# A change to a kernel

A Trainium2 kernel in raw Bass. Each change is traced through the code before it is run; then its result is given, and at the end why.

## The inputs

From the reference program:

~~~python
D_MODEL = 1024
BATCH = 1
SEQ = 256
DEPTH = 2
DEC_BATCH = 8
DEC_SEQ = 4
PAST_LEN = 2048
PAGE_SIZE = 128
D_A = 3 * D_MODEL // 8
A_HEADS = 4
A_HEAD_DIM = D_A // A_HEADS
CHUNK = 128
D_B = 3 * D_MODEL // 8
POOL_WINDOWS = (2, 4, 8, 16)
N_POOL_GROUPS = len(POOL_WINDOWS)
POOL_GD = D_B // N_POOL_GROUPS
MAX_WINDOW = max(POOL_WINDOWS)
POOL_BUF = MAX_WINDOW - 1
D_X = D_MODEL - D_A - D_B
X_HEADS = 4
X_HEAD_DIM = D_X // X_HEADS
N_MEM = 256
D_IN = 2 * D_A + D_B + D_X
D_FF = ((8 * D_MODEL // 3) + 255) // 256 * 256
N_EXPERTS = 8
TOP_K = 2
D_FF_E = 7 * D_MODEL // 2
N_DENSE = (DEPTH + 1) // 2
N_MOE = DEPTH // 2
EPS = 1e-6
kernel_name = "hybrid_gmlp_pool_memxattn_decode_step"
_drawn_inputs = setup_inputs
def setup_inputs(seed: int = 0) -> dict:
    key = jax.random.key(seed)
    ks = iter(jax.random.split(key, 32))
    f32 = jnp.float32
    def nrm(shape, scale):
        return jax.random.normal(next(ks), shape, f32) * scale
    def gain(shape):
        return 1.0 + 0.05 * jax.random.normal(next(ks), shape, f32)
    return {
        "x_prompt": nrm((BATCH, SEQ, D_MODEL), 1.0),
        "x_sample": nrm((DEC_BATCH, DEC_SEQ, D_MODEL), 1.0),
        "mem_prompt": nrm((BATCH, N_MEM, D_MODEL), 1.0),
        "state_pool": nrm((DEPTH, DEC_BATCH, POOL_BUF, D_B), 1.0),
        "cache_mem_k": nrm((DEPTH, DEC_BATCH, N_MEM, X_HEADS, X_HEAD_DIM), 1.0),
        "cache_mem_v": nrm((DEPTH, DEC_BATCH, N_MEM, X_HEADS, X_HEAD_DIM), 1.0),
        "g_mix_norm": gain((DEPTH, D_MODEL)),
        "w_in": nrm((DEPTH, D_MODEL, D_IN), D_MODEL ** -0.5),
        "g_v": gain((DEPTH, D_A)),
        "w_spatial": nrm((DEPTH, A_HEADS, CHUNK, CHUNK), 0.5 * CHUNK ** -0.5),
        "b_spatial": gain((DEPTH, A_HEADS, CHUNK)),
        "w_pool": nrm((DEPTH, N_POOL_GROUPS, POOL_GD, POOL_GD), POOL_GD ** -0.5),
        "s_pool": gain((DEPTH, D_B)),
        "g_mem": gain((DEPTH, D_MODEL)),
        "w_mem_kv": nrm((DEPTH, D_MODEL, 2 * D_X), D_MODEL ** -0.5),
        "g_group": gain((DEPTH, D_MODEL)),
        "w_out": nrm((DEPTH, D_MODEL, D_MODEL), D_MODEL ** -0.5),
        "g_ffn_norm": gain((DEPTH, D_MODEL)),
        "w_dense_gate": nrm((N_DENSE, D_MODEL, D_FF), D_MODEL ** -0.5),
        "w_dense_up": nrm((N_DENSE, D_MODEL, D_FF), D_MODEL ** -0.5),
        "w_dense_down": nrm((N_DENSE, D_FF, D_MODEL), D_FF ** -0.5),
        "w_router": nrm((N_MOE, D_MODEL, N_EXPERTS), D_MODEL ** -0.5),
        "w_moe_gate": nrm((N_MOE, N_EXPERTS, D_MODEL, D_FF_E), D_MODEL ** -0.5),
        "w_moe_up": nrm((N_MOE, N_EXPERTS, D_MODEL, D_FF_E), D_MODEL ** -0.5),
        "w_moe_down": nrm((N_MOE, N_EXPERTS, D_FF_E, D_MODEL), D_FF_E ** -0.5),
        "g_final": gain((D_MODEL,)),
    }
def setup_inputs(seed=0):
    import zlib
    import numpy as np
    out = dict(_drawn_inputs(seed))
    spreads = {}
    factors = {}
    for name, (base, spread) in spreads.items():
        noise = np.random.default_rng([zlib.crc32(name.encode()), seed]).standard_normal(out[name].shape)
        drawn = base * np.exp(spread * noise) if base else spread * noise
        out[name] = __import__('jax').numpy.asarray(drawn.astype(out[name].dtype))
    for name, factor in factors.items():
        out[name] = (out[name] * factor).astype(out[name].dtype)
    return out
~~~

## The kernel

This version passes the check below. Parts that the changes do not touch are left out, as marked.

~~~python
from contextlib import ExitStack
import concourse.bass as bass
import concourse.mybir as mybir
import numpy as np
D, SEQ, DEPTH, NREQ, REQT = 1024, 256, 2, 8, 4
DA = DB = 384
DX, HEADS, HD, NMEM = 256, 4, 64, 256
AH, AHD = 4, 96
WINDOWS, GD, PBUF = (2, 4, 8, 16), 96, 15
FF, NE, FFE = 2816, 8, 3584
EPS = 1e-6
P = 128
KD = D // P
NS = NREQ * REQT
NT = SEQ + NS
ROWS = (P, P, NS)
CW = 2048
RAWS, SPL = 6, 3
KV_CH, Q_CH, CK_CH, UV_CH, CV_CH, WO_CH = 2, 1, 2, 5, 2, 4
MIX_CH = Q_CH + CK_CH + UV_CH + CV_CH + WO_CH
# ... lines 21 to 24 left out
C_UP = DEPTH * KV_CH + MIX_CH
C_DOWN = C_UP + UP_CH
C_MIX1 = C_DOWN + DOWN_CH
C_MOE = C_MIX1 + MIX_CH
# ... lines 29 to 35 left out
FAR = 8192.0
# ... lines 37 to 42 left out
NORMS = 7
N_MEM, N_MIX, N_V, N_A, N_B, N_O, N_FFN = range(NORMS)
# ... lines 45 to 47 left out
def _columns():
    at, n = {}, 0
    for name, width in (("ident", P), ("gains", DEPTH * 4 * KD),
                        ("pool0", 4 * SEQ), ("pool1", 4 * P), ("pool_s", 4 * NS), ("pool_st", 4 * NS),
                        ("bias", DEPTH * 2 * AH), ("fold", HEADS * NS),
                        ("before", P), ("ones", P), ("slots", P), ("router", KD * NE)):
# ... lines 54 to 60 left out
G_MEM, G_MIX, G_GROUP, G_FFN = range(4)
def build(nc, io):
    F, FR, I32 = mybir.dt.float32, mybir.dt.float32r, mybir.dt.int32
    ACT, ALU, AX = mybir.ActivationFunctionType, mybir.AluOpType, mybir.AxisListType
    ctx = ExitStack()
    with ctx:
        sb = lambda n, s, d=F: ctx.enter_context(nc.sbuf_tensor(n, s, d))
        sem = lambda n: ctx.enter_context(nc.semaphore(n))
        raw = sb("raw", [P, RAWS, CW])
        whi = sb("whi", [P, SPL, CW], FR)
        wlo = sb("wlo", [P, SPL, CW], FR)
        const = sb("const", [P, N_CONST])
        ss = sb("ss", [P, NORMS, 3])
# ... lines 74 to 81 stand in the diff
        y_slots = nc.dram_tensor("y_slots", [Y_ROWS + P, D], F, kind="Internal").ap()
        def phase():
            return ExitStack()
        early = phase()
        ph = lambda n, s, d=F: early.enter_context(nc.sbuf_tensor(n, s, d))
        xT = ph("xT", [P, KD, NT])
        hT_hi = ph("hT_hi", [P, KD, NT], FR)
        hT_lo = ph("hT_lo", [P, KD, NT], FR)
# ... lines 90 to 94 left out
        with phase() as second_half:
            ph = lambda n, s, d=F: second_half.enter_context(nc.sbuf_tensor(n, s, d))
# ... lines 97 to 101 left out
        with phase() as room:
            ph = lambda n, s, d=F: room.enter_context(nc.sbuf_tensor(n, s, d))
            qs_hi = ph("qs_hi", [P, 2, NREQ * DIAG], FR)
            qs_lo = ph("qs_lo", [P, 2, NREQ * DIAG], FR)
# ... lines 106 to 117 left out
        sPT = [t[:, :, :].rearrange("p k t -> p (k t)") for t in (hT_hi, hT_lo)]
# ... lines 119 to 122 left out
        xg = stage[:, :, :].rearrange("p a b -> p (a b)").rearrange("p (k t) -> p k t", k=KD)
        prob = xn[:, :, :].rearrange("p a b -> p (a b)")[:, 0:8 * NMEM].rearrange("p (g m) -> p g m", g=8)
        with phase() as room:
            ph = lambda n, s, d=F: room.enter_context(nc.sbuf_tensor(n, s, d))
            HT = ph("HT", [P, NF, 2, NT], FR)
# ... lines 128 to 130 left out
        with phase() as room:
            ph = lambda n, s, d=F: room.enter_context(nc.sbuf_tensor(n, s, d))
            gT_hi = ph("gT_hi", [P, 2, KD, P], FR)
            gT_lo = ph("gT_lo", [P, 2, KD, P], FR)
# ... lines 135 to 137 left out
            eT_hi = ph("eT_hi", [P, 2, 2, P], FR)
            eT_lo = ph("eT_lo", [P, 2, 2, P], FR)
            with phase() as last_half:
                ph2 = lambda n, s, d=F: last_half.enter_context(nc.sbuf_tensor(n, s, d))
                got = ph2("got", [P, 3, D])
            y_rows = ph("y_rows", [P, D])
            y_hi = ph("y_hi", [P, D], FR)
            y_lo = ph("y_lo", [P, D], FR)
            sel = ph("sel", [P, 3, P])
# ... lines 147 to 153 stand in the diff
            left = ph("left", [P, 3, NE])
            mask = ph("mask", [P, 4, NE])
            expo = ph("expo", [P, 3, NE])
            gden = ph("gden", [P, 3])
            gate = ph("gate", [P, 3, NE])
            posm = ph("posm", [P, 3, NE])
# ... lines 160 to 180 left out
        bank = [ctx.enter_context(nc.psum_tensor(f"bank{i}", [P, 512], F)) for i in range(8)]
# ... lines 182 to 184 left out
        ident = C("ident")
# ... lines 186 to 193 left out
        before, ones, slots = C("before"), C("ones"), C("slots")
        router = C("router").rearrange("p (k e) -> p k e", k=KD)
# ... lines 196 to 205 left out
        hi_ready, lo_ready, chunk_used = sem("hi_ready"), sem("lo_ready"), sem("chunk_used")
# ... lines 207 to 214 left out
        x_turned, xT_ok, hx_hi, hx_lo = sem("x_turned"), sem("xT_ok"), sem("hx_hi"), sem("hx_lo")
        sq_out, ssum_out, ss_done, ms_out = sem("sq_out"), sem("ssum_out"), sem("ss_done"), sem("ms_out")
        diag_out, rB_done, rB_out = sem("diag_out"), sem("rB_done"), sem("rB_out")
        act_chain, dve_chain, pool_chain = sem("act_chain"), sem("dve_chain"), sem("pool_chain")
        S = {n: sem(n) for n in (
            "kv_out", "q_out", "qs_out", "kT_done", "kT_out", "sc_done", "max_out", "exp_done", "smax_out",
# ... lines 221 to 227 stand in the diff
            "to_row_out", "from_row_out", "got_added", "zero_set", "left_hi", "left_lo", "xn_blank", "xg_out", "xm_blank", "xm_turned", "ticked", "settled")}
        zero_filled, x_spread, rows_in, y_saved, got_in = (
            sem(n) for n in ("zero_filled", "x_spread", "rows_in", "y_saved", "got_in"))
        stored, final_stored = sem("stored"), sem("final_stored")
        block = ctx.enter_context(nc.Block())
        def fill(eng, rows, n):
            blank = zero.rearrange("p (a d) -> p a d", a=1)
            eng.dma_start(rows.rearrange("r (b d) -> (r b) d", b=4).rearrange("(p a) d -> p a d", p=P),
                          blank.to_broadcast([P, n // 32, D // 4])).then_inc(zero_filled, 16)
# ... lines 237 to 244 stand in the diff
            c, row = c
            if not (isinstance(c, int) and c < RAWS):
                sp.wait_ge(lo_ready, c - RAWS + 1)
            sp.dma_start(raw[:, slot, :], io["stream"][bass.ds(row * P, P), :]).then_inc(raw_full[slot], 16)
        def split_hi(act, c, lap, slot):
            act.wait_ge(raw_full[slot], 16 * lap + 16)
            if not (isinstance(c, int) and c < SPL):
                act.wait_ge(chunk_used, c - SPL + 1)
            nc.scalar.activation(whi[:, slot % SPL, :], raw[:, slot, :], ACT.Copy).then_inc(hi_ready, 1)
        def split_lo(dve, c, slot):
            dve.wait_ge(hi_ready, c + 1)
            nc.vector.tensor_tensor(wlo[:, slot % SPL, :], raw[:, slot, :], whi[:, slot % SPL, :].bitcast(F),
                                    ALU.subtract).then_inc(lo_ready, 1)
        def hi_static(act, *cs):
            for c in cs:
                split_hi(act, c, c // RAWS, c % RAWS)
        def lo_static(dve, *cs):
            for c in cs:
                split_lo(dve, c, c % RAWS)
        def mm3(out, a_hi, a_lo, b_hi, b_lo, start, stop, **kw):
            nc.tensor.matmul(out, a_hi, b_hi, start=start, stop=False, **kw)
            nc.tensor.matmul(out, a_hi, b_lo, start=False, stop=False, **kw)
            return nc.tensor.matmul(out, a_lo, b_hi, start=False, stop=stop, **kw)
# ... lines 268 to 279 left out
        def times(l, ffn):
            return KD * (2 * l + ffn)
        @block.sync
        def _(sp):
# ... lines 284 to 322 left out
            for t in range(3):
                out = io["y_prompt"][t * P:(t + 1) * P, :] if t < 2 else io["y_sample"]
                sp.wait_ge(S["fin_out"], t + 1)
                sp.dma_start(out, xm[0:ROWS[t], t, :]).then_inc(final_stored, 16)
# ... lines 327 to 329 left out
        def _(pool):
            n_chain = [0]
            def link(ins):
                n_chain[0] += 1
                ins.then_inc(pool_chain, 1)
                pool.wait_ge(pool_chain, n_chain[0])
# ... lines 336 to 343 left out
            def power_of_x(u, n):
                for k in range(KD):
                    if u == 1 and k == KD - 1:
                        pool.wait_ge(chunk_used, C_DOWN + DOWN_CH - 1)
# ... lines 348 to 353 left out
                pool.wait_ge(ms_out, u + 1)
# ... lines 355 to 365 left out
            pool.wait_ge(chunk_used, DEPTH * KV_CH)
            zero_pair(qs)
            for l in range(DEPTH):
# ... lines 369 to 391 left out
                pool.wait_ge(chunk_used, C_LAYER[l] + 10)
# ... lines 393 to 399 left out
                if l == 0:
                    pool.wait_ge(S["zero_set"], 2)
                    for n in range(FILLS - 2):
                        pool.wait_ge(chunk_used, C_UP + 1 + n)
# ... lines 404 to 407 left out
            pool.wait_ge(S["xm_out"], 6)
# ... lines 409 to 436 left out
        def _(act):
            n_chain = [0]
            def link(ins):
                n_chain[0] += 1
                ins.then_inc(act_chain, 1)
                act.wait_ge(act_chain, n_chain[0])
# ... lines 443 to 461 left out
            def hi_of_x(l, which, *blocks):
                for k in blocks:
                    nc.scalar.activation(hT_hi[:, k, :], xT[:, k, :], ACT.Copy,
                                         scale=gains[:, l, which, k:k + 1]).then_inc(hx_hi, 1)
            def with_gain(k):
                nc.scalar.activation(xg[:, k, :], xT[:, k, :], ACT.Copy, scale=gains[:, 1, G_FFN, k:k + 1])\
                    .then_inc(S["xg_out"], 1)
            def square_of_x(u, k):
                if k == 0 and u:
                    act.wait_ge(ss_done, u)
                if k == 0:
                    act.wait_ge(S["zero_set"], 2)
                if k > 2:
                    act.wait_ge(ssum_out, (KD - 1) * u + k - 2)
                nc.scalar.activation(sq[:, k % 2, :] if k else ssum[:, 0:NT], xT[:, k, :], ACT.Square).then_inc(sq_out, 1)
            def keep_kv(l):
                act.wait_ge(rstd_ok, 1)
                act.wait_ge(chunk_used, KV_CH * (l + 1))
# ... lines 480 to 508 left out
            for l in range(DEPTH):
# ... lines 510 to 522 left out
                for t in range(3):
                    act.wait_ge(S["v_done"], 3 * l + t + 1)
                    act.wait_ge(rstd_ok, rstd_event(l, E_MIX))
                    last = nc.scalar.activation(vg[0:ROWS[t], t, :], bank[t][0:ROWS[t], 0:DA], ACT.Gelu_apprx_tanh,
                                                scale=rstd[0:ROWS[t], N_MIX, t:t + 1])
# ... lines 528 to 530 left out
                hi_static(act, c0 + 8, c0 + 9)
                act.wait_ge(chunk_used, c0 + 10)
                for t in range(3):
                    last = nc.scalar.activation(ug[0:ROWS[t], t, :], bank[t][0:ROWS[t], 0:DA], ACT.Gelu_apprx_tanh,
                                                scale=rstd[0:ROWS[t], N_MIX, t:t + 1])
                last.then_inc(S["ug_out"], 1)
                hi_static(act, c0 + 10, c0 + 11, c0 + 12)
# ... lines 538 to 549 left out
                act.wait_ge(chunk_used, c0 + 12)
                nc.scalar.activation(os_rows[:, :], bank[6][:, 0:DX], ACT.Copy, scale=rden[:, 8:9])\
                    .then_inc(S["os_rows_out"], 1)
                hi_static(act, c0 + 13)
                turn_hi(l, (2, 3))
                act.wait_ge(S["os_done"], l + 1)
                nc.scalar.activation(ob[0:NS, 2, :], bank[7][0:NS, 0:DX], ACT.Copy).then_inc(S["o_out"], 1)
                act.wait_ge(S["o_out"], l + 1)
                sum_squares(ob, N_O, (2,))
                turn_hi(l, (4, 5))
# ... lines 560 to 588 stand in the diff
                    def silu(f, j):
                        act.wait_ge(S["gp_out"], f + 1)
                        nc.scalar.activation(gs[:, j % 2, :], gs[:, j % 2, :], ACT.Silu).then_inc(S["silu_out"], 1)
                    with nc.scalar.Fori(0, NF // RAWS) as i:
                        for j in range(RAWS):
                            silu(RAWS * i + j, j)
                            at = C_UP + 3 + j
                            split_hi(act, C_UP + 3 + RAWS * i + j, i + at // RAWS, at % RAWS)
                    for f in range(NF // RAWS * RAWS, NF):
                        silu(f, f)
                        hi_static(act, C_UP + 3 + f)
                    for m in range(KD // 2):
                        hi_static(act, C_DOWN + 3 * m + 3)
                        for j in (2 * m, 2 * m + 1):
                            act.wait_ge(S["x_dense"], j + 3)
                            hi_of_x(1, G_MIX, j)
                            square_of_x(1, j)
                            if j % 2 == 0 or m < 3:
                                hi_static(act, C_DOWN + 3 * m + 4 + j % 2)
            act.wait_ge(stored, 16 * (MEM_STORES + LAYER_STORES * DEPTH))
            act.wait_ge(rstd_ok, rstd_event(1, E_FFN))
            for t in range(3):
                if t == 2:
                    act.wait_ge(S["xm_blank"], 1)
                for n in range(2):
                    act.wait_ge(S["xm_turned"], 2 * t + n + 1)
                    nc.scalar.activation(xm[0:ROWS[t], t, n * 512:(n + 1) * 512], bank[ROW_BANKS[2 * t + n]][0:ROWS[t], :],
                                         ACT.Copy, scale=rstd[0:ROWS[t], N_FFN, t:t + 1]).then_inc(S["xm_out"], 1)
            for t in range(3):
                for n in range(2):
                    act.wait_ge(S["rows_turned"], 2 * t + n + 1)
                    nc.scalar.activation(x[0:ROWS[t], t, n * 512:(n + 1) * 512], bank[ROW_BANKS[2 * t + n]][0:ROWS[t], :],
                                         ACT.Copy).then_inc(S["x_rows_out"], 1)
            act.wait_ge(S["rounds_ok"], 1)
            n_rounds = nc.scalar.value_load(rounds[0:1, 0:1], min_val=1, max_val=MAX_ROUNDS)
            with nc.scalar.Fori(0, n_rounds) as r:
# ... lines 625 to 638 left out
                def silu_of(cb, s, extra=0):
                    act.wait_ge(chunk_used, cb + 3 * s - 1 + RAWS * extra)
# ... lines 641 to 645 left out
                def y_left_of(w, cb):
                    act.wait_ge(chunk_used, cb + EXP_CH)
# ... lines 648 to 663 left out
                def expert(e, j, last):
# ... lines 665 to 674 left out
                    if last:
# ... lines 676 to 679 left out
                        act.wait_ge(chunk_used, cb + EXP_CH - 2)
# ... lines 681 to 702 left out
                with nc.scalar.Fori(nc.scalar.snap((1 >> r) * 2), 3) as m:
                    act.wait_ge(chunk_used, cb + (m - 2) - SPL + 1)
# ... lines 705 to 713 left out
                act.wait_ge(chunk_used, cb)
# ... lines 715 to 725 left out
        def _(dve):
            V = nc.vector
            n_chain = [0]
            def link(ins):
                n_chain[0] += 1
                ins.then_inc(dve_chain, 1)
                dve.wait_ge(dve_chain, n_chain[0])
# ... lines 733 to 739 left out
            def turn_lo(l, blocks=range(KD)):
                for k in blocks:
                    dve.wait_ge(turned_hi, KD * l + k + 1)
                    V.scalar_tensor_tensor(out=hT_lo[:, k, :], in0=bank[TURN_BANKS[k % 3]][:, 0:NT],
                                           scalar=gains[:, l, G_GROUP, k:k + 1], in1=hT_hi[:, k, :].bitcast(F),
                                           op0=ALU.mult, op1=ALU.subtract).then_inc(turned_lo, 1)
            def mem_lo_of(l, blocks=range(KD)):
                for k in blocks:
                    dve.wait_ge(mem_hi, KD * l + k + 1)
                    V.scalar_tensor_tensor(out=(hM[1] if l else hT_lo)[:, k, 0:NMEM],
                                           in0=xT[:, k, 0:NMEM], scalar=gains[:, l, G_MEM, k:k + 1],
                                           in1=(hM[0] if l else hT_hi)[:, k, 0:NMEM].bitcast(F),
                                           op0=ALU.mult, op1=ALU.subtract).then_inc(mem_lo, 1)
            def lo_of_x(l, which, *blocks):
                for k in blocks:
                    dve.wait_ge(hx_hi, times(l, which == G_FFN) + k + 1)
                    V.scalar_tensor_tensor(out=hT_lo[:, k, :], in0=xT[:, k, :], scalar=gains[:, l, which, k:k + 1],
                                           in1=hT_hi[:, k, :].bitcast(F), op0=ALU.mult, op1=ALU.subtract).then_inc(hx_lo, 1)
            def mean_of_x(u, n, b):
                dve.wait_ge(ss_done, u + 1)
                V.tensor_scalar(ms[:, n, :], bank[b][:, 0:6].rearrange("p (t a) -> p t a", a=2)[:, :, 0], 1.0 / D, EPS,
                                ALU.mult, ALU.add).then_inc(ms_out, 1)
            def spread_rstd(l, e, n):
                dve.wait_ge(rstd_ok, rstd_event(l, e))
                for t in range(3):
                    last = V.tensor_scalar(diag[:, t * P:t * P + ROWS[t]], ident[:, 0:ROWS[t]], rstd[:, n, t:t + 1], None,
# ... lines 766 to 775 left out
            V.tensor_tensor(wlo[:, 0, 0:CW // 2], raw[:, 0, 0:CW // 2], whi[:, 0, 0:CW // 2].bitcast(F), ALU.subtract)\
# ... lines 777 to 779 left out
            V.tensor_tensor(wlo[:, 0, CW // 2:], raw[:, 0, CW // 2:], whi[:, 0, CW // 2:].bitcast(F), ALU.subtract)\
                .then_inc(lo_ready, 1)
            mem_lo_of(0, (4, 5, 6, 7))
            lo_static(dve, 1)
            mem_lo_of(1)
            lo_static(dve, 2, 3)
            spread_rstd(0, E_MIX, N_MIX)
            for k in range(KD + 1):
# ... lines 788 to 790 left out
                if k:
                    lo_of_x(0, G_MIX, k - 1)
                if k == 1:
                    lo_static(dve, 4)
                if k == 4:
                    keep_rB(1, 4)
            lo_static(dve, 5)
            for l in range(DEPTH):
                c0 = C_LAYER[l]
# ... lines 800 to 807 stand in the diff
                dve.wait_ge(chunk_used, c0 + 3)
                dve.wait_ge(rB_out, 2 * l + 1)
                for f in range(2):
                    V.scalar_tensor_tensor(out=qT[:, f, :], in0=bank[4 + f][:, 0:NT], scalar=HD ** -0.5,
# ... lines 812 to 822 left out
                link(last)
                for f, p in halves:
                    last = V.tensor_tensor(own(qs[1], f, p), sample_q(f, p), own(qs[0], f, p).bitcast(F), ALU.subtract)
                last.then_inc(S["qs_out"], 1)
                lo_static(dve, c0 + 4)
                for n, i in enumerate((2, 3, 0, 1)):
                    dve.wait_ge(S["sc_done"], 4 * l + n + 1)
                    link(V.reduce_max(mx[:, 2 * i:2 * i + 2], bank[4 + i][:, :].rearrange("p (g m) -> p g m", g=2), AX.X))
                    V.tensor_scalar(nmx[:, 2 * i:2 * i + 2], mx[:, 2 * i:2 * i + 2], -1.0, None, ALU.mult)\
                        .then_inc(S["max_out"], 1)
                    if n == 1:
                        lo_static(dve, c0 + 5)
                lo_static(dve, c0 + 6)
                dve.wait_ge(chunk_used, c0 + 5)
                link(V.reduce_max(mx[:, 8:9], bank[3][:, 0:NMEM], AX.X))
                V.tensor_scalar(nmx[:, 8:9], mx[:, 8:9], -1.0, None, ALU.mult).then_inc(S["smax_out"], 1)
                lo_static(dve, c0 + 7)
                dve.wait_ge(S["sexp_done"], l + 1)
                link(V.reciprocal(rden[:, :], den[:, :]))
                lo_static(dve, c0 + 8, c0 + 9)
# ... lines 843 to 875 left out
                for t in range(3):
                    dve.wait_ge(S["mix_done"], 3 * l + t + 1)
                    r = ROWS[t]
# ... lines 879 to 885 left out
                for t in range(3):
                    r = ROWS[t]
# ... lines 888 to 895 left out
                lo_static(dve, c0 + 13)
# ... lines 897 to 899 left out
                lo_static(dve, c0 + 14)
                turn_lo(l, (7,))
                lo_static(dve, c0 + 15)
                def mixed(k):
                    if k == 0:
                        dve.wait_ge(chunk_used, c0 + 14)
                    if k >= 4:
                        dve.wait_ge(S["block_done"], 4 * l + k - 3)
                    V.tensor_tensor(xT[:, k, :], xT[:, k, :], bank[(2, 3, 4, 5, 6, 7, 0, 1)[k]][:, 0:NT], ALU.add)\
                        .then_inc(S["x_mixed"], 1)
                    dve.wait_ge(S["x_mixed"], KD * l + k + 1)
# ... lines 911 to 923 stand in the diff
                    spread_rstd(0, E_FFN, N_FFN)
                    keep_rB(2, 1)
                    dve.wait_ge(stored, 16 * (MEM_STORES + LAYER_STORES))
                    dve.wait_ge(rB_out, 2)
                    def hidden(f, j, split):
                        dve.wait_ge(chunk_used, C_UP + 1 + f)
# ... lines 930 to 938 left out
                        V.tensor_tensor(rows[:, bass.ds(f * 2 * NT + NT, NT)], us[:, j % 2, :], hi.bitcast(F), ALU.subtract)\
                            .then_inc(S["H_out"], 1)
                        split()
                    dve.sem_inc(S["x_dense"], 2)
                    with V.Fori(0, NF // RAWS) as i:
                        for j in range(RAWS):
                            hidden(RAWS * i + j, j, lambda: split_lo(dve, C_UP + 3 + RAWS * i + j, (C_UP + 3 + j) % RAWS))
                    for f in range(NF // RAWS * RAWS, NF):
                        hidden(f, f, lambda: lo_static(dve, C_UP + 3 + f))
                    for m in range(KD // 2):
                        lo_static(dve, C_DOWN + 3 * m + 3)
                        for j in (2 * m, 2 * m + 1):
                            if j % 2:
                                dve.wait_ge(chunk_used, C_DOWN + 3 * m + 3)
                            else:
                                dve.wait_ge(S["yT_done"], m + 1)
                            V.tensor_tensor(xT[:, j, :], xT[:, j, :], bank[6 + j % 2][:, 0:NT], ALU.add)\
                                .then_inc(S["x_dense"], 1)
                            lo_of_x(1, G_MIX, j)
                            if j % 2 == 0 or m < 3:
                                lo_static(dve, C_DOWN + 3 * m + 4 + j % 2)
            dve.wait_ge(stored, 16 * (MEM_STORES + LAYER_STORES * DEPTH))
            V.memset(logits[:, :, :], 0.0)
            V.memset(mask[:, :, :], 0.0)
            V.memset(gate[:, :, :], 0.0)
            V.tensor_scalar(base[:, :], slots[:, 0:NE], float(SLOTS), 1.0, ALU.mult, ALU.add)
# ... lines 965 to 979 stand in the diff
            for t in range(3):
                r = ROWS[t]
                last = V.match_replace(left[0:r, t, :], top[0:r, t, :], logits[0:r, t, :], NEVER)
            link(last)
# ... lines 984 to 988 left out
            for t0, t1, r in ((0, 2, P), (2, 3, NS)):
                last = V.tensor_scalar(posm[0:r, t0:t1, :], mask[0:r, t0:t1, :], FAR, -FAR, ALU.mult, ALU.add)
            link(last)
            dve.wait_ge(S["pos_done"], 1)
            for t0, t1, r in ((0, 2, P), (2, 3, NS)):
                last = V.tensor_tensor(posm[0:r, t0:t1, :], posm[0:r, t0:t1, :],
                                       bank[1][0:r, P_AT + t0 * NE:P_AT + t1 * NE].rearrange("p (t e) -> p t e", e=NE), ALU.add)
            link(last)
            link(V.reduce_max(cmax[:, :], bank[1][0:1, P_AT + 3 * NE:P_AT + 4 * NE], AX.X))
            V.tensor_scalar(over[:, 0:1], cmax[:, :], float(P), 1.0, ALU.is_gt, ALU.add)
            link(V.tensor_scalar(over[:, 1:2], cmax[:, :], float(2 * P), None, ALU.is_gt))
            V.tensor_tensor(rounds[:, :], over[:, 0:1], over[:, 1:2], ALU.add).then_inc(S["rounds_ok"], 1)
            def select(e):
                for t in range(3):
                    last = V.tensor_scalar(sel[:, t, :], slots[:, :], posm[:, t, e:e + 1], None, ALU.is_equal)
                last.then_inc(S["sel_out"], 1)
            select(0)
            for t in range(3):
                last = V.tensor_tensor(key[:, t, :], posm[:, t, :], base[:, :], ALU.add)
            link(last)
            link(V.tensor_tensor(key[:, :, :], key[:, :, :], mask[:, 0:3, :], ALU.mult))
            for t in range(3):
                last = V.max(best[:, t, :], key[:, t, :])
            link(last)
            for j in range(2):
                last = V.tensor_scalar(to_row[:, j, :], best[:, :, j], -1.0, None, ALU.add)
            last.then_inc(S["to_row_out"], 1)
            dve.wait_ge(rstd_ok, rstd_event(1, E_FFN))
            for t0, t1, r in ((0, 2, P), (2, 3, NS)):
# ... lines 1018 to 1023 stand in the diff
            with V.Fori(0, n_rounds) as r:
                def regs(e):
                    q = V.snap(r * NE + e)
                    return q, V.snap(r * (NE - 1) + e), V.snap(q * EXP_CH + (C_MOE + 2)), V.snap(q * STEPS)
# ... lines 1028 to 1034 left out
                def choose():
# ... lines 1036 to 1038 left out
                    for t in range(3):
                        last = V.tensor_tensor(spot[:, t, :], posm[:, t, :], shelf[:, :], ALU.add)
                    settle(last)
                def choices(j):
                    V.tensor_tensor(weigh[:, j, :, :], pick[:, j, :, :], gate[:, :, :], ALU.mult)
                    V.tensor_tensor(stand[:, j, :, :], pick[:, j, :, :], spot[:, :, :], ALU.mult)
                    settle(V.tensor_tensor(place[:, j, :, :], pick[:, j, :, :], posm[:, :, :], ALU.mult))
# ... lines 1046 to 1088 left out
                def y_right_of(w, cb):
                    dve.wait_ge(chunk_used, cb + EXP_CH)
                    dve.wait_ge(y_saved, w * 16 + 16)
                    V.tensor_copy(y_rows[:, 512:D], bank[7][:, :]).then_inc(S["y_out"], 1)
                def y_lo_of():
                    for n in range(2):
                        dve.wait_ge(S["y_hi_out"], r * 2 + n + 1)
                        V.tensor_tensor(y_lo[:, n * 512:(n + 1) * 512], bank[6 + n][:, :],
                                        y_hi[:, n * 512:(n + 1) * 512].bitcast(F), ALU.subtract).then_inc(S["y_last_out"], 1)
# ... lines 1098 to 1216 left out
        def _(pe):
            T = nc.tensor
# ... lines 1219 to 1251 left out
            def spread_rstd(n_th, b):
                pe.wait_ge(diag_out, n_th)
                T.matmul(bank[b][:, 0:NT], ones, diag[:, :], start=True, stop=True).then_inc(rB_done, 1)
# ... lines 1255 to 1270 left out
            for l in range(DEPTH):
                for k in range(KD):
# ... lines 1273 to 1282 left out
                    if k % 4 == 3:
                        m.then_inc(chunk_used, 1)
# ... lines 1285 to 1297 left out
            for l in range(DEPTH):
                c0 = C_LAYER[l]
                def queries(k):
                    if k == 0:
                        arrived(c0 + 2)
                    pe.wait_ge(hx_lo, times(l, 0) + k + 1)
# ... lines 1304 to 1306 left out
                    if k == KD - 1:
                        m.then_inc(chunk_used, 1)
# ... lines 1309 to 1332 left out
                for c in (0, 1):
# ... lines 1334 to 1340 left out
                    m.then_inc(chunk_used, 1)
# ... lines 1342 to 1344 left out
                m.then_inc(chunk_used, 1)
# ... lines 1346 to 1353 left out
                m.then_inc(chunk_used, 1)
# ... lines 1355 to 1357 left out
                m.then_inc(chunk_used, 1)
# ... lines 1359 to 1364 left out
                m.then_inc(chunk_used, 1)
# ... lines 1366 to 1368 left out
                m.then_inc(chunk_used, 1)
# ... lines 1370 to 1411 left out
                def sample_values(c):
# ... lines 1413 to 1419 left out
                    m.then_inc(chunk_used, 1)
# ... lines 1421 to 1446 left out
                def project(k, *ds):
                    for d in ds:
                        c = c0 + 12 + d // 4 * 2 + k // 4
                        m = mm3(bank[(2, 3, 4, 5, 6, 7, 0, 1)[d]][:, 0:NT], blk(whi, c, 4 * (k % 4) + d % 4),
                                blk(wlo, c, 4 * (k % 4) + d % 4), hT_hi[:, k, :], hT_lo[:, k, :], k == 0, k == KD - 1)
                    return m
                def project_left(k):
# ... lines 1454 to 1458 left out
                    if k % 4 == 3:
                        m.then_inc(chunk_used, 1)
# ... lines 1461 to 1466 left out
                m.then_inc(chunk_used, 1)
# ... lines 1468 to 1473 left out
                pe.sem_inc(chunk_used, 1)
                def first_up(k):
                    if k == 0:
                        arrived(C_UP)
                    pe.wait_ge(hx_lo, times(l, 1) + k + 1)
                    for w in range(2):
                        m = mm3(bank[2 + w][:, 0:NT], blk(whi, C_UP, 2 * k + w), blk(wlo, C_UP, 2 * k + w), hT_hi[:, k, :],
                                hT_lo[:, k, :], k == 0, k == KD - 1)
# ... lines 1482 to 1492 stand in the diff
                    (route if l else first_up)(k)
                if l == 0:
                    sums_of_x(0, 0)
                    def up(f, j, middle=None):
                        arrived(C_UP + f)
                        if not isinstance(f, int) or f > 1:
                            pe.wait_ge(S["gp_out"], f - 1)
                        for k in range(KD):
                            if middle and k == 5:
                                middle()
                            for w in range(2):
                                m = mm3(bank[2 + 2 * (j % 2) + w][:, 0:NT], blk(whi, C_UP + j, 2 * k + w),
                                        blk(wlo, C_UP + j, 2 * k + w), hT_hi[:, k, :], hT_lo[:, k, :], k == 0, k == KD - 1)
                        m.then_inc(chunk_used, 1)
                    up(1, 1, lambda: spread_rstd(2, 1))
                    with T.Fori(0, NF // RAWS) as i:
# ... lines 1509 to 1512 left out
                    def down(i, j):
                        pe.wait_ge(S["x_dense"], 4 * i + j + 1)
                        for f in range(NF):
# ... lines 1516 to 1520 left out
                            m = mm3(bank[6 + j % 2][:, 0:NT], blk(whi, C_DOWN + b // 16, b % 16),
                                    blk(wlo, C_DOWN + b // 16, b % 16), HT[:, f, 0, :], HT[:, f, 1, :], f == 0, f == NF - 1)
                            if b % 16 == 15 or (f == NF - 1 and j % 2):
                                m.then_inc(chunk_used, 1)
                        if j % 2 == 0:
                            m.then_inc(S["yT_done"], 1)
                    with T.Fori(0, DOWN_CH // RAWS) as i:
                        for j in range(4):
                            down(i, j)
            sums_of_x(2, 1)
            def row_block(t, n, src):
                for k in range(4 * n, 4 * n + 4):
# ... lines 1533 to 1548 stand in the diff
            T.matmul(counts, before, mask[:, :, :].rearrange("p t e -> p (t e)"), start=True, stop=True)
            for t in range(3):
                last = T.matmul(counts[:, (t + 1) * NE:], ones, mask[:, t:t + 1, :].to_broadcast([P, 3 - t, NE]),
                                start=False, stop=True, skip_group_check=True)
            last.then_inc(S["pos_done"], 1)
            for t in range(3):
                for n in range(2):
                    pe.wait_ge(S["xm_out"], 2 * t + n + 1)
                    row_block(t, n, xT).then_inc(S["rows_turned"], 1)
            pe.wait_ge(S["rounds_ok"], 1)
            n_rounds = T.value_load(rounds[0:1, 0:1], min_val=1, max_val=MAX_ROUNDS)
            with T.Fori(0, n_rounds) as r:
                def regs(e):
                    q = T.snap(r * NE + e)
                    return q, T.snap(r * (NE - 1) + e), T.snap(q * EXP_CH + (C_MOE + 2)), T.snap(q * STEPS)
                def gather(b):
                    for k in range(4 * b, 4 * b + 4):
                        for t in range(3):
                            last = T.matmul(bank[b][:, (k % 4) * P:(k % 4 + 1) * P], xm[:, t, k * P:(k + 1) * P],
                                            sel[:, t, :], start=t == 0, stop=t == 2)
                    last.then_inc(S["gat_done"], 1)
                def turn_rows(b):
                    for k in range(4 * b, 4 * b + 4):
                        last = T.transpose(bank[b][:, (k % 4) * P:(k % 4 + 1) * P], rows_e[:, k * P:(k + 1) * P], ident)
                    last.then_inc(S["gat_done"], 1)
                def turn_sel():
                    for t in range(3):
                        rr = ROWS[t]
                        last = T.transpose(bank[0][:, t * P:t * P + rr], sel[0:rr, t, :], ident[0:rr, 0:rr])
                    last.then_inc(S["selT_done"], 1)
                def gate_up(cb, off, s, half_, j, extra=0):
# ... lines 1580 to 1584 left out
                    m.then_inc(chunk_used, 1)
# ... lines 1586 to 1590 left out
                def down(cb, g0, off, s, extra=0):
# ... lines 1592 to 1598 left out
                    m.then_inc(chunk_used, 1)
# ... lines 1600 to 1658 left out
                pe.wait_ge(S["x_rows_out"], 6)
# ... lines 1660 to 1804 left out
~~~

## The check

Each version is built for the chip and then run in the instruction-level simulator with its race detector on. The run must end, and the outputs must be finite and agree with the reference within bounds. A version can fail by a data race, a semaphore race, a deadlock, NaN or inf, wrong values, a read of memory that it has not written, or a refusal by the build. The simulator fills memory that was never written with NaN and refuses most reads of bytes that still belong to an earlier tile. The race detector takes semaphore waits and drains, with what follows from them, as order. Queue order serves between TensorE's matmuls and transposes, except in the row-tile case below; on another engine it does not order a compute instruction's write after an earlier compute instruction's read, whatever the distance. It also counts as data races, when nothing orders them, two engines on one PSUM bank and 32-partition quadrant, reads included; two matmuls from different row tiles of one tiling mode into one bank and quadrant; and two Pool instructions in which different Q7 cores both read or both write the same 16 partitions, the cores being counted from each operand's start partition. A wait on an engine's compute instruction covers its earlier compute instructions. Most reads of SBUF or PSUM bytes last written under another tensor's name are refused, padding included.

## Change 1, to the kernel above

~~~diff
--- before.py
+++ after.py
@@ -74,8 +74,6 @@
         ms = sb("ms", [P, NORMS, 3])
         rstd = sb("rstd", [P, NORMS, 3])
         half = sb("half", [P, 3])
-        rt_hi = sb("rt_hi", [P, KD, NE], FR)
-        rt_lo = sb("rt_lo", [P, KD, NE], FR)
         junk = sb("junk", [P, D], mybir.dt.bfloat16)
         zero = sb("zero", [P, 256])
         x_slots = nc.dram_tensor("x_slots", [NE * SLOTS, D], F, kind="Internal").ap()
@@ -147,7 +145,6 @@
             selT = ph("selT", [P, NT], FR)
             x = ph("x", [P, 3, D])
             xm = ph("xm", [P, 3, D])
-            logitsT = ph("logitsT", [NE, NT])
             logits = ph("logits", [P, 3, NE])
             top = ph("top", [P, 3, 8])
             nfirst = ph("nfirst", [P, 3])
@@ -221,7 +218,7 @@
             "sexp_done", "v_done", "vg_out", "v_out", "xb_done", "xb_out", "PT_done", "PT_out", "sPT_done",
             "sPT_out", "ug_out", "o_done", "os_rows_out", "os_done", "o_out", "dT_done", "dT_out", "mix_done", "a_out",
             "y_done", "b_out", "op_out", "block_done", "x_mixed", "gp_out", "silu_out", "hf_out", "H_out", "yT_done",
-            "x_dense", "rt_out", "rows_turned", "x_rows_out", "xm_out", "logit_done", "logitT_out", "logit_turned",
+            "x_dense", "rows_turned", "x_rows_out", "xm_out", "logit_done", "logits_in",
             "logit_out", "exp2_out", "pos_in", "pos_done", "rounds_ok", "pos_moved", "sel_out",
             "selT_done", "selT_out", "gat_done", "gat_hi", "gat_lo", "esilu", "eh_out", "eT_done", "eT_hi_out", "eT_out",
             "y_hi_out", "y_out", "y_last_out", "scat_done", "x_added", "fin_out",
@@ -237,8 +234,8 @@
         FILLS = UP_CH // RAWS * RAWS + 2
         MEM_BANKS = (0, 1, 4, 5)
         TURN_BANKS = (0, 1, 6)
-        ROW_BANKS = (3, 4, 5, 6, 7, 2)
-        L_AT, P_AT = 32, 64
+        ROW_BANKS = (5, 6, 7, 2, 3, 4)
+        P_AT = 64
         LAST_ORDER = (0, 2, 1, 3, 4, 5)
         flat = lambda z: z[:, :, :].rearrange("p a b -> p (a b)")
         def load_chunk(sp, c, slot):
@@ -560,29 +557,31 @@
                 hi_static(act, c0 + 14)
                 turn_hi(l, (6, 7))
                 hi_static(act, c0 + 15)
-                for k in range(4):
-                    act.wait_ge(S["x_mixed"], KD * l + k + 1)
-                    square_of_x(2 * l, k)
                 c_next = (C_UP, C_MOE)[l]
-                hi_static(act, c_next)
-                act.wait_ge(chunk_used, c0 + 15)
-                hi_of_x(l, G_FFN, 0, 1, 2, 3)
                 if l:
                     act.wait_ge(stored, 16 * (MEM_STORES + LAYER_STORES * DEPTH))
+                    for k in range(KD):
+                        act.wait_ge(S["x_mixed"], KD * l + k + 1)
+                        with_gain(k)
+                        square_of_x(2 * l, k)
+                        if k in (3, 4):
+                            hi_static(act, c_next + k - 3)
+                else:
                     for k in range(4):
-                        with_gain(k)
-                hi_static(act, c_next + 1)
-                for k in (4, 5, 6):
-                    act.wait_ge(S["x_mixed"], KD * l + k + 1)
-                    square_of_x(2 * l, k)
-                act.wait_ge(chunk_used, c0 + 16)
-                hi_of_x(l, G_FFN, 4, 5, 6)
-                act.wait_ge(S["x_mixed"], KD * l + KD)
-                hi_of_x(l, G_FFN, 7)
-                square_of_x(2 * l, 7)
-                if l:
-                    for k in range(4, KD):
-                        with_gain(k)
+                        act.wait_ge(S["x_mixed"], k + 1)
+                        square_of_x(0, k)
+                    hi_static(act, c_next)
+                    act.wait_ge(chunk_used, c0 + 15)
+                    hi_of_x(l, G_FFN, 0, 1, 2, 3)
+                    hi_static(act, c_next + 1)
+                    for k in (4, 5, 6):
+                        act.wait_ge(S["x_mixed"], k + 1)
+                        square_of_x(0, k)
+                    act.wait_ge(chunk_used, c0 + 16)
+                    hi_of_x(l, G_FFN, 4, 5, 6)
+                    act.wait_ge(S["x_mixed"], KD)
+                    hi_of_x(l, G_FFN, 7)
+                    square_of_x(0, 7)
                 if l == 0:
                     act.sem_inc(y_saved, 16)
                     hi_static(act, C_UP + 2)
@@ -800,8 +799,6 @@
                 dve.wait_ge(S["kT_done"], l + 1)
                 V.tensor_copy(kT[:, :, :].rearrange("p a b -> p (a b)"), bank[2][:, :]).then_inc(S["kT_out"], 1)
                 if l:
-                    link(V.tensor_copy(rt_hi[:, :, :], router))
-                    V.tensor_tensor(rt_lo[:, :, :], router, rt_hi[:, :, :].bitcast(F), ALU.subtract).then_inc(S["rt_out"], 1)
                     mean_of_x(1, N_MIX, 0)
                     spread_rstd(1, E_MIX, N_MIX)
                     keep_rB(3, 1)
@@ -911,13 +908,16 @@
                 for k in range(4):
                     mixed(k)
                 lo_static(dve, (C_UP, C_MOE)[l])
-                lo_of_x(l, G_FFN, 0, 1, 2, 3)
+                if l == 0:
+                    lo_of_x(l, G_FFN, 0, 1, 2, 3)
                 mixed(4)
                 mixed(5)
-                lo_static(dve, (C_UP, C_MOE)[l] + 1)
+                if l == 0:
+                    lo_static(dve, C_UP + 1)
                 mixed(6)
                 mixed(7)
-                lo_of_x(l, G_FFN, 4, 5, 6, 7)
+                if l == 0:
+                    lo_of_x(l, G_FFN, 4, 5, 6, 7)
                 if l == 0:
                     mean_of_x(0, N_FFN, 0)
                     lo_static(dve, C_UP + 2)
@@ -965,15 +965,14 @@
             V.tensor_scalar(shelf[:, :], slots[:, 0:NE], float(P), None, ALU.mult)
             V.memset(posm[:, :, :], -FAR)
             dve.wait_ge(S["logit_done"], 1)
-            V.tensor_copy(logitsT[:, :], bank[2][0:NE, 0:NT]).then_inc(S["logitT_out"], 1)
-            mean_of_x(2, N_FFN, 1)
-            dve.wait_ge(S["logit_turned"], 1)
             for t in range(3):
-                last = V.tensor_copy(logits[0:ROWS[t], t, :], bank[1][0:ROWS[t], L_AT + t * NE:L_AT + (t + 1) * NE])
-            link(last)
+                last = V.tensor_copy(logits[0:ROWS[t], t, :], bank[2 + t][0:ROWS[t], 0:NE])
+            last.then_inc(S["logits_in"], 1)
+            dve.wait_ge(S["logits_in"], 1)
             for t in range(3):
                 last = V.max(top[0:ROWS[t], t, :], logits[0:ROWS[t], t, :])
             link(last)
+            mean_of_x(2, N_FFN, 1)
             for t in range(3):
                 last = V.memset(top[0:ROWS[t], t, 2:8], -NEVER)
             link(last)
@@ -1018,6 +1017,7 @@
                 last = V.scalar_tensor_tensor(out=nfirst[0:r, t0:t1], in0=top[0:r, t0:t1, 0], scalar=-1.0,
                                               in1=rstd[0:r, N_FFN, t0:t1], op0=ALU.mult, op1=ALU.mult)
             last.then_inc(S["logit_out"], 1)
+            lo_static(dve, C_MOE + 1)
             dve.sem_inc(S["x_added"], 3)
             dve.wait_ge(S["rounds_ok"], 1)
             n_rounds = V.value_load(rounds[0:1, 0:1], min_val=1, max_val=MAX_ROUNDS)
@@ -1482,11 +1482,10 @@
                     if k == KD - 1:
                         m.then_inc(chunk_used, 1)
                 def route(k):
-                    if k == 0:
-                        pe.wait_ge(S["rt_out"], 1)
-                    pe.wait_ge(hx_lo, times(l, 1) + k + 1)
-                    mm3(bank[2][0:NE, 0:NT], rt_hi[:, k, :], rt_lo[:, k, :], hT_hi[:, k, :], hT_lo[:, k, :], k == 0, False)
-                    m = T.matmul(bank[2][0:NE, 0:NT], rt_lo[:, k, :], hT_lo[:, k, :], start=False, stop=k == KD - 1)
+                    pe.wait_ge(S["xg_out"], k + 1)
+                    for t in range(3):
+                        m = T.matmul(bank[2 + t][0:ROWS[t], 0:NE], xg[:, k, t * P:t * P + ROWS[t]], router[:, k, :],
+                                     start=k == 0, stop=k == KD - 1)
                     if k == KD - 1:
                         m.then_inc(S["logit_done"], 1)
                 for k in range(KD):
@@ -1533,16 +1532,9 @@
                     last = T.transpose(bank[ROW_BANKS[2 * t + n]][0:ROWS[t], (k % 4) * P:(k % 4 + 1) * P],
                                        src[:, k, t * P:t * P + ROWS[t]], ident)
                 return last
-            pe.wait_ge(S["xg_out"], 4)
-            row_block(0, 0, xg).then_inc(S["xm_turned"], 1)
-            pe.wait_ge(S["logitT_out"], 1)
-            pe.wait_ge(ms_out, 3)
-            for t in range(3):
-                last = T.transpose(bank[1][0:ROWS[t], L_AT + t * NE:L_AT + (t + 1) * NE], logitsT[:, t * P:t * P + ROWS[t]],
-                                   ident[0:NE, 0:NE])
-            last.then_inc(S["logit_turned"], 1)
-            pe.wait_ge(S["xg_out"], KD)
-            for t, n in ((0, 1), (1, 0), (1, 1), (2, 0), (2, 1)):
+            for t, n in ((0, 0), (0, 1), (1, 0), (1, 1), (2, 0), (2, 1)):
+                if (t, n) == (1, 1):
+                    pe.wait_ge(S["logits_in"], 1)
                 row_block(t, n, xg).then_inc(S["xm_turned"], 1)
             pe.wait_ge(S["pos_in"], 1)
             counts = bank[1][:, P_AT:P_AT + 4 * NE]
~~~

### Trace

1. Hunks in order.
   - `rt_hi`, `rt_lo` and `logitsT` are dropped.
   - Semaphores `rt_out`, `logitT_out` and `logit_turned` go; `logits_in` is new.
   - `ROW_BANKS` becomes (5,6,7,2,3,4) and `L_AT` goes.
   - ScalarE, layer 1: no `hi_of_x`; `with_gain(k)` and `square_of_x(2,k)` run per k, with the splits of C_MOE and C_MOE+1 at k = 3 and 4. Layer 0 keeps its old order.
   - VectorE, layer 1: no router split, no `lo_of_x`, and `lo_static` of C_MOE+1 moves behind `logit_out`.
   - VectorE logits: copied from banks 2, 3, 4, with `mean_of_x(2)` later.
   - TensorE: `route(k)` writes banks 2, 3, 4 from `xg` and `router` after `xg_out`. The logit transposes go, and `row_block(1,1)` waits on `logits_in`.

2. Dropped names. The printed uses of `rt_hi`, `rt_lo`, `logitsT`, `rt_out`, `logitT_out`, `logit_turned` and `L_AT` are all removed by the diff. SBUF only shrinks, so no space sum is needed.

3. Operands of the new matmul. `xg[:, k, t*P:...]` is fp32 with 128 partitions and 128, 128 or 32 columns, and `router[:, k, :]` is fp32 of 8 columns. The output is `bank[2+t][0:ROWS[t], 0:NE]`, fp32 within one bank. Contraction is over 128 partitions, which gives token rows by experts. That agrees with `logits[0:ROWS[t], t, :]`. Each of the three groups has its own bank, so a `start` in one clears no bits of another. The shapes are sound.

4. Values. Both versions carry the gain: `with_gain` scales xT by `gains[:, 1, G_FFN, k]`, as `hi_of_x(1, G_FFN)` did. The logits remain unscaled by rstd in both. Plain fp32 replaces the split sums. Nothing here suggests wrong values.

5. Does anything still wait for the missing `hx_hi`/`hx_lo` counts? `times(1,1)` = 24 was used by `route` and by layer 1's `lo_of_x`. Those calls are gone. Queries use `times(l,0)` = 16 for l = 1, reached by layer 0's two passes. No stranded waiter is printed.

6. Splits. `split_hi` of C_MOE waits `chunk_used` ≥ C_MOE−2 = c0+14, and C_MOE+1 needs c0+15. TensorE reaches both before any `route` wait. VectorE's `lo_static(C_MOE)` after `mixed(3)` needs the ScalarE split issued at k = 3. That split needs `x_mixed` = 8+4 and, inside `square_of_x(2,3)`, `ssum_out` ≥ 7·2+1 = 15. The sums are kept up on Pool as before, and Pool's deciding lines are left out. The late `lo_static(C_MOE+1)` finds `hi_ready` already raised, and VectorE needs nothing from chunk C_MOE+1 before it. No cycle shows.

7. Does `xg` overwrite stage data still being stored? The `stored` wait stands ahead of the first `with_gain`, with the full total, so earlier readers are finished.

8. Layer 1 hand-over of the projection banks. `project` writes block d to `bank[(2,3,4,5,6,7,0,1)[d]][:, 0:NT]`, all 128 partitions. VectorE drains them in `mixed(k)`: k = 0 reads bank 2, k = 1 bank 3, k = 2 bank 4. Each increments `x_mixed` to 9, 10, 11 in layer 1.
   `route(0)` has one wait: `pe.wait_ge(S["xg_out"], k + 1)`, that is 1. It then writes t = 0 into bank 2, t = 1 into bank 3, t = 2 into bank 4. The question is whether `xg_out` ≥ 1 covers `mixed(1)` and `mixed(2)`.

9. Following that back: `xg_out` = 1 comes from `with_gain(0)`, behind `act.wait_ge(S["x_mixed"], KD * l + k + 1)` = 9. So only `mixed(0)` is covered. VectorE's read of bank 3 in `mixed(1)` comes after that increment, and the read of bank 4 later still. The `stored` wait concerns DMA stores; its contributions are partly unprinted, but nothing printed ties them to `x_mixed`.

10. Could another TensorE wait cover them? The diff's last context line there is `for k in range(KD):`, followed directly by `(route if l else first_up)(k)`, so no wait hides inside that loop. Before it, TensorE's own projection progress raises `chunk_used` and `block_done`, which VectorE waits for: the opposite direction. Splits c0+14 and c0+15 are made before `mixed(0)` in VectorE's order, so `arrived` on those chunks covers no mixed read. The lines around `project_left` are partly left out; the printed ones have no `x_mixed` wait.

11. What closed this earlier? The old `route` waited `hx_lo` ≥ `times(l,1)+k+1`, and VectorE raised that in `lo_of_x(l, G_FFN, 0, ...)` after `mixed(0)` to `mixed(3)`. Thus banks 2 to 5 were drained. Layer 0's `first_up` still has that cover. In layer 1 the removal of `lo_of_x` took it away.

12. Consequence. TensorE's write of `bank[3][0:128, 0:8]` and VectorE's read of `bank[3][:, 0:NT]` share bytes, with no semaphore between them. Bank 4 is the same, on quadrant 0 for 32 rows. The Trainium skill's PSUM page says software must semaphore-guard by bank and quadrant; the chip neither arbitrates nor stalls. Actual timing may put the mixed reads early, since TensorE still has blocks 4 to 7 to finish. That would keep values right, but it is not an order.

13. Remaining hand-overs. `row_block(0,0)` writes bank 5 after `route(7)`, which waited for `xg_out` = 8 and hence `x_mixed` = 16. Banks 5, 6, 7, 0 and 1 are therefore drained. Blocks (1,1), (2,0), (2,1) write banks 2, 3, 4 behind `logits_in`, raised by the last of the three copies, which covers the earlier two. `mean_of_x(2)` reads bank 1 before `pos_in` admits `counts`. The second row loop waits for each `xm_out`. These places close.

14. Weighing. The unordered pair on banks 3 and 4 is present on every schedule for a detector that takes waits and drains, with what follows from them, as order. Deadlock, NaN and refusal have no support. Doubt remains for the unprinted TensorE lines before the loop. The forecast is a data race between `route(0)` and `mixed(1)`/`mixed(2)`.

Verdict before the run: it fails with a data race (chance of passing: 17 in 100).

### Result

The version failed with a data race.

~~~text
PsumBankConflict: PSUM bank conflict (core 0): PE WRITE(bank3) and the earlier DVE READ(bank3) both use PSUM bank 3, partitions 0-31, and nothing orders them: the earlier instruction is DVE instruction #401 and engine PE is only synchronized with DVE instructions through #400.
Prior Instruction I-3169 : DVE TensorTensor wait:S[x_mixed]>=9 out=[dt.float32@xT_set+288:[[2304, 128], [1, 288]]] in=[dt.float32@xT_set+288:[[2304, 128], [1, 288]], dt.float32@bank3_set:[[512, 128], [1, 288]]] op=AluOpType.add  update:S[x_mixed]++1
Current Instruction I-6898 :  PE Matmult out=[dt.float32@bank3_set:[[512, 128], [1, 8]]] in=[dt.float32@const_set+2512:[[2576, 128], [1, 8]], dt.float32@stage_set+128:[[2304, 128], [1, 128]]] start_tensor_calc=True stop_tensor_calc=False tile_size=(128, 128) tile_position=(0, 0) 
~~~

## Trying a fix

Steps 8 to 11 already found this fault. DVE #401, with `S[x_mixed]>=9`, is `mixed(1)` reading bank 3; the PE Matmult with an 8-column output there is `route(0)`, t = 1. PE knows DVE only through #400, `mixed(0)`. A wait at 11 covers bank 4 too. Separately, removing `logit_turned` left the `logits` memset unawaited before its copies; `link` restores that.

~~~diff
--- before.py
+++ after.py
@@ -964,5 +964,5 @@
             V.tensor_scalar(base[:, :], slots[:, 0:NE], float(SLOTS), 1.0, ALU.mult, ALU.add)
             V.tensor_scalar(shelf[:, :], slots[:, 0:NE], float(P), None, ALU.mult)
-            V.memset(posm[:, :, :], -FAR)
+            link(V.memset(posm[:, :, :], -FAR))
             dve.wait_ge(S["logit_done"], 1)
             for t in range(3):
@@ -1483,4 +1483,6 @@
                         m.then_inc(chunk_used, 1)
                 def route(k):
+                    if k == 0:
+                        pe.wait_ge(S["x_mixed"], KD * l + 3)
                     pe.wait_ge(S["xg_out"], k + 1)
                     for t in range(3):
~~~

The third increment of layer 1 brings `x_mixed` to 11, so banks 2, 3 and 4 are drained before `route(0)` writes them. `mixed(0)` to `mixed(2)` need nothing from `route`, so no cycle forms. The `link` orders the `logits` memset before its copies, and `dve_chain` stays in step because `link` counts itself. Remaining risk is a second hazard on left-out lines in the moved router path, though most printed hand-overs close. Chance of passing: 80 in 100.

The patched version passed the check.

With the wait on `x_mixed` and the `link` both in place, the run shows no further race or deadlock; it does not show that the wait alone would have passed, and it was not run on a chip. The wait cures the bank race and keeps the change's new router path. The bank 2 matmul of `route(0)` now also waits for `mixed(1)` and `mixed(2)`, which its own bank does not need. No run tested the `link` on the `posm` memset alone, so its need is not proven.

## Why change 1 failed

The rule that decides is that two engines on one bank and quadrant need an order between them. It stands in the check's description and in the Trainium skill's page "PSUM — Partial Sum Buffer". Before the change, the `hx_lo` wait in `route` stood behind `lo_of_x`, which follows `mixed(3)`. By that page the chip does not arbitrate: an overlap raises `PSUM_COLLISION`, and a colliding read mostly returns wrong data. Timing may keep the accesses apart.

The trace in hindsight. Steps 8 to 11 decided it and hold: they compared the count that the new wait reaches with the banks that `route(0)` writes.

One place was missed. `V.memset(logits[:, :, :], 0.0)` is followed by `tensor_copy` into `logits` with only `logit_done` between, which TensorE raises without waiting for the memset. The old round trip from `logitT_out` to `logit_turned` ordered the two. The `link` in the patched version orders them again; whether the check would have refused the version without it was not run.

Step 13's `pos_in` and step 6's Pool sums rested on left-out lines. The result settles step 14's doubt about unprinted TensorE waits: none covered bank 3.

To carry over. When a matmul's output moves to banks that another engine is draining, or a wait is replaced by one from a different engine, compute which drain the new wait's count reaches and compare it with every bank the first trip writes. Where a cross-engine round trip is deleted, also check the writes on one engine that it had kept in order.
